# A change to a kernel

A Trainium2 kernel in raw Bass. Each change is traced through the code before it is run; then its result is given, and at the end why.

## The inputs

From the reference program:

~~~python
D_MODEL = 1024
BATCH = 1
SEQ = 1024
DEPTH = 1
HG_HEADS = 4
HG_DK = 128
HG_DV = 128
HG_WIDTH = HG_HEADS * HG_DK
HG_CHUNK = 64
DA_HEADS = 4
DA_HEAD = 64
DA_VDIM = 2 * DA_HEAD
DA_QK_WIDTH = DA_HEADS * 2 * DA_HEAD
DA_WIDTH = DA_HEADS * DA_VDIM
Q_BLOCK = 128
ROPE_THETA = 10000.0
N_GROUPS = 4
EXPERTS_PER_GROUP = 8
N_EXPERTS = N_GROUPS * EXPERTS_PER_GROUP
TOP_K = 2
D_FF_EXPERT = 512
MOE_BLOCK = 128
EPS = 1e-6
IN_COLS = 4 * HG_WIDTH + 2 * DA_QK_WIDTH + DA_WIDTH + 2 * D_MODEL
HEAD_DIM = 64
MIX_WIDTH = D_MODEL
A_HEADS = (MIX_WIDTH // 2) // HEAD_DIM
A_KV_HEADS = 2
A_GROUP = A_HEADS // A_KV_HEADS
B_HEADS = (MIX_WIDTH // 2) // HEAD_DIM
WINDOW = 128
BLOCK = 128
D_FF = 4 * D_MODEL
A_Q_W = A_HEADS * HEAD_DIM
A_KV_W = A_KV_HEADS * HEAD_DIM
B_W = B_HEADS * HEAD_DIM
IN_SPLITS = tuple(np.cumsum([A_Q_W, A_KV_W, A_KV_W, B_W, B_W, B_W]).tolist())
IN_WIDTH = A_Q_W + 2 * A_KV_W + 3 * B_W + B_HEADS
_drawn_inputs = setup_inputs
def setup_inputs(seed=0):
    out = dict(first_inputs(seed))
    for name, value in second_inputs(seed + 1).items():
        if name != "x":
            out[name + "_2"] = value
    return out
def setup_inputs(seed=0):
    import zlib
    import numpy as np
    out = dict(_drawn_inputs(seed))
    spreads = {}
    factors = {'hg_out_norm': 3.116,
     'b_router_group': 3.491,
     'attn_norm_g_2': 5.658,
     'q_norm_a_2': 8.0,
     'k_norm_a_2': 8.0,
     'sink_logits_2': 193.978,
     'q_norm_b_2': 8.0,
     'k_norm_b_2': 8.0,
     'mlp_norm_g_2': 3.506}
    for name, (base, spread) in spreads.items():
        noise = np.random.default_rng([zlib.crc32(name.encode()), seed]).standard_normal(out[name].shape)
        drawn = base * np.exp(spread * noise) if base else spread * noise
        out[name] = __import__('jax').numpy.asarray(drawn.astype(out[name].dtype))
    for name, factor in factors.items():
        out[name] = (out[name] * factor).astype(out[name].dtype)
    return out
~~~

## The kernel

This version passes the check below. Parts that the changes do not touch are left out, as marked.

~~~python
from contextlib import ExitStack
import math
import numpy as np
import concourse.bass as bass
import concourse.mybir as mybir
from concourse.alu_op_type import AluOpType as ALU
ACT = mybir.ActivationFunctionType
AX = mybir.AxisListType
F32, F32R, BF16, I32 = mybir.dt.float32, mybir.dt.float32r, mybir.dt.bfloat16, mybir.dt.int32
P = 128
S, D = 1024, 1024
NT, ND = S // P, D // P
# ... lines 13 to 17 left out
DA_H, DA_D = 4, 64
# ... lines 19 to 26 left out
HD, AH, AKV, BH = 64, 8, 2, 8
# ... lines 28 to 49 left out
    def at(self, name, kb, shape, dt=F32):
# ... lines 51 to 61 left out
        at = self.mem.at
# ... lines 63 to 73 left out
    def sem(self, name):
        self.nsem += 1
        self.sems.append(self.nc.alloc_semaphore(name=f"{name}_{self.nsem}"))
        return self.sems[-1]
# ... lines 78 to 87 left out
class FirstColumns:
    BETWEEN = 3
    def __init__(self, v, w, cols, gain, raw_kb, hi_kb, lo_kb, gain_kb, small_kb, ready, free, link_name):
        at, sem = v.mem.at, v.sem
# ... lines 92 to 97 left out
        self.hi_done, self.lo_done = sem("first_hi_done"), sem("first_lo_done")
# ... lines 99 to 109 left out
    def high(self, act, ks):
        for k in ks:
            act.wait_ge(self.landed[k // 4], 16)
            act.activation(self.hi[:, k, :], self.raw_of(k), ACT.Copy).then_inc(self.hi_done, 1)
    def low(self, dve, ks):
        for k in ks:
            dve.wait_ge(self.hi_done, k + 1)
            dve.tensor_tensor(self.lo[:, k, :], self.raw_of(k), self.hi[:, k, :].bitcast(F32), ALU.subtract).then_inc(self.lo_done, 1)
# ... lines 118 to 125 left out
    def act_high(self, act, t):
        for h in range(2):
            act.wait_ge(self.turned, 2 * t + h + 1)
            act.activation(self.part(self.v.act_hi, t, h), self.turned_part(t, h), ACT.Copy).then_inc(self.act_hi_done, 1)
# ... lines 130 to 159 left out
    def multiply(self, pe, t):
# ... lines 161 to 165 left out
        for k in range(ND):
            if t == 0:
                pe.wait_ge(self.lo_done, k + 1)
# ... lines 169 to 180 left out
class FirstOfInput(FirstColumns):
# ... lines 182 to 220 left out
    def vector(self, dve):
        _, then = chain(dve, self.link)
        self.norm(dve, then, 0, self.xs(0))
        self.low(dve, range(ND // 2))
        self.act_low(dve, 0)
        self.low(dve, range(ND // 2, ND))
# ... lines 227 to 239 left out
        at = v.mem.at
# ... lines 241 to 277 left out
        _, then = chain(dve, self.link)
# ... lines 279 to 295 left out
class Tile:
    def __init__(self, kind, parts, cols, act, k, first, last, b0=0):
        self.kind, self.parts, self.cols, self.act, self.k = kind, parts, cols, act, k
        self.first, self.last, self.b0 = first, last, b0
        self.after = None
        self.units = NT if kind == "nat" else 2 * (cols // P)
class Ring:
    def __init__(self, v):
        self.v = v
        self.landed = [v.sem(f"w_landed{i}") for i in range(RING)]
        self.hi_done, self.lo_done = v.sem("w_hi_done"), v.sem("w_lo_done")
    def load_first(self, sp, tiles):
        for i in range(RING):
            (ap, c0, c1), = tiles[i].parts
            sp.dma_start(self.v.w_raw[:, i, c0:c1], ap).then_inc(self.landed[i], 16)
    def high_first(self, act):
        for i in range(RING):
            act.wait_ge(self.landed[i], 16)
            act.activation(self.v.w_hi[:, i, :], self.v.w_raw[:, i, :], ACT.Copy).then_inc(self.hi_done, 1)
    def low_first(self, pool):
        for i in range(RING):
            pool.wait_ge(self.hi_done, i + 1)
            pool.tensor_tensor(self.v.w_lo[:, i, :], self.v.w_raw[:, i, :], self.v.w_hi[:, i, :].bitcast(F32), ALU.subtract).then_inc(self.lo_done, 1)
# ... lines 319 to 321 left out
class LastColumns:
    def __init__(self, v, w, gain, act, raw_kb, hi_kb, lo_kb, gain_kb, junk_kb, xs_kb, start, free, freed, xs=4, junk_dt=F32):
        at, sem = v.mem.at, v.sem
# ... lines 325 to 333 left out
        self.hi_done, self.lo_done = sem("last_hi_done"), sem("last_lo_done")
# ... lines 335 to 343 left out
    def high(self, act):
        for k in range(ND):
            act.wait_ge(self.landed[k // 4], 16)
            act.activation(self.hi[:, k, :], self.raw[:, k, :], ACT.Copy).then_inc(self.hi_done, 1)
    def low(self, pool):
        for k in range(ND):
            pool.wait_ge(self.hi_done, k + 1)
            pool.tensor_tensor(self.lo[:, k, :], self.raw[:, k, :], self.hi[:, k, :].bitcast(F32), ALU.subtract).then_inc(self.lo_done, 1)
    def multiply(self, pe, t):
# ... lines 353 to 359 left out
        for k in range(ND):
            if t == 0:
                pe.wait_ge(self.lo_done, k + 1)
# ... lines 363 to 403 left out
def dense_stage(v, tiles, dve_program, act_steps=None, act_after=None, sp_before=None, sp_steps=None, sems=None, prelude=None, tail=None, ring=None, head=None):
    nc, sem = v.nc, v.sem
    started = RING if ring else 0
    ring = ring or Ring(v)
    landed, hi_done, lo_done, used = ring.landed, ring.hi_done, ring.lo_done, sem("w_used")
# ... lines 409 to 411 left out
    with nc.Block() as block:
        @block.sync
        def _(sp):
            def load(sp, i):
                if i >= RING:
                    sp.wait_ge(lo_done, i - RING + 1)
                for ap, c0, c1 in turns[i][0].parts:
# ... lines 419 to 433 left out
        for i, (tile, units, n) in enumerate(turns):
            count[i % RING] += 16 * len(tile.parts)
# ... lines 436 to 442 left out
        def _(act):
            def high(act, i):
# ... lines 445 to 448 left out
                act.activation(v.w_hi[:, i % RING, :cols], v.w_raw[:, i % RING, :cols], ACT.Copy).then_inc(hi_done, 1)
# ... lines 450 to 463 left out
        def _(pool):
            def low(pool, i):
                cols = turns[i][0].cols
                pool.wait_ge(hi_done, i + 1)
                pool.tensor_tensor(v.w_lo[:, i % RING, :cols], v.w_raw[:, i % RING, :cols],
                                   v.w_hi[:, i % RING, :cols].bitcast(F32), ALU.subtract).then_inc(lo_done, 1)
            if head:
                head.gpsimd(pool)
            for i in range(started, len(turns)):
                low(pool, i)
# ... lines 474 to 485 left out
        def _(pe):
# ... lines 487 to 496 left out
            for i, (tile, units, n) in enumerate(turns):
                pe.wait_ge(lo_done, i + 1)
# ... lines 499 to 530 left out
class Heads:
    def __init__(self, v, name, dst, heads, at_kb):
        at, sem = v.mem.at, v.sem
        self.dst, self.h = dst, heads
        self.sq = at(name + "_sq", at_kb, [P, heads * HD])
        self.ss = at(name + "_ss", at_kb + 2, [P, NT, heads])
        self.rt = at(name + "_rt", at_kb + 2.25, [P, NT, heads])
        self.r = at(name + "_r", at_kb + 2.5, [P, NT, heads])
        self.tmp = at(name + "_tmp", at_kb + 2.75, [P, NT, heads])
# ... lines 540 to 578 left out
    at = v.mem.at
# ... lines 580 to 587 left out
GATE_BLOCKS, HG_BLOCKS = 2 * ND, ND
BLOCK_MM = 3 * ND
class GateColumns:
    def __init__(self, v):
        at, sem = v.mem.at, v.sem
# ... lines 593 to 599 left out
        self.hi_done, self.lo_done = sem("gate_hi_done"), sem("gate_lo_done")
        self.ready, self.read = sem("gate_ready"), sem("gate_read")
        self.stored = [sem(f"gate_stored{i}") for i in range(2)]
        self.drop_to = 2 * HG_BLOCKS + 12
    def raw_of(self, b):
        return (self.raw[b % 2] if b else self.raw_first)[:, :, :]
    def bank_of(self, n):
        if n < 2 * HG_BLOCKS:
            return (1, 5)[n % 2]
        return (7, 1)[n % 2] if n < self.drop_to else 7
    def read_before(self, n):
        same = [m for m in range(n) if self.bank_of(m) == self.bank_of(n) and (m < 2 * HG_BLOCKS) == (n < 2 * HG_BLOCKS)]
        return same[-1] + 1 if same else 0
    def load(self, sp, b):
        if b >= 2:
            sp.wait_ge(self.lo_done, b - 1)
        c = COL["gate_hg"] + b * P
        sp.dma_start(self.raw_of(b), self.v.d["w_in"][:, c:c + P].rearrange("(k p) c -> p k c", p=P)).then_inc(self.landed[b % 2], 16)
    def high(self, act, b):
# ... lines 619 to 621 left out
        act.activation(self.hi[b % 2][:, :, :], self.raw_of(b), ACT.Copy).then_inc(self.hi_done, 1)
    def low(self, pool, b):
        pool.wait_ge(self.hi_done, b + 1)
        pool.tensor_tensor(self.lo[b % 2][:, :, :], self.raw_of(b), self.hi[b % 2][:, :, :].bitcast(F32), ALU.subtract).then_inc(self.lo_done, 1)
    def matmuls(self, pe):
        v = self.v
        for n in range(2 * GATE_BLOCKS):
            b, half = divmod(n, 2)
            t = slice(half * N, half * N + N)
            pe.wait_ge(self.lo_done, b + 1)
# ... lines 632 to 644 left out
    def keep(self, act, n):
# ... lines 646 to 648 left out
        act.activation(self.staged[:, n % 2, :], self.v.bank[self.bank_of(n)][:, :], ACT.Copy).then_inc(self.read, 1)
# ... lines 650 to 653 left out
def project1_stage(v):
    nc, at, sem, d = v.nc, v.mem.at, v.sem, v.d
# ... lines 656 to 674 left out
    v.gates = GateColumns(v)
# ... lines 676 to 720 left out
    def dve_program(dve):
        done, then = chain(dve, link)
# ... lines 723 to 728 left out
        def norm(name, heads, gain, before, meanwhile=None):
            n = 8 * index[name]
            for t in range(NT) if n else ():
                dve.wait_ge(ready, n + t + 1)
                heads.take(dve, then, v.bank[t][:, :], t, free)
            dve.wait_ge(free, n + NT)
            for t in range(NT):
                heads.stat(dve, then, t)
            heads.mean(dve)
            heads.inverse(dve, then)
            for t in range(NT):
                heads.scale(dve, then, t, gains[:, gain, :])
                rotate(dve, done, then, heads.dst(t), cos[:, t, :], sin[:, t, :], rot, turned_in)
# ... lines 742 to 754 left out
def hgrn_stage(v):
    nc, at, sem, d = v.nc, v.mem.at, v.sem, v.d
    gates = v.gates
# ... lines 758 to 789 left out
    with nc.Block() as block:
        @block.sync
        def _(sp):
# ... lines 793 to 797 left out
            for b in range(HG_BLOCKS):
                gates.load(sp, b + 2)
                if b == HG_BLOCKS - 2:
# ... lines 801 to 805 left out
        def _(act):
# ... lines 807 to 817 left out
            def rows(h):
                for half in range(2):
# ... lines 820 to 823 left out
                    act.activation(k_rows[:, 4 * half:4 * half + 4, :],
                                   v.bank[0][:, :].rearrange("p (t c) -> p t c", t=4), ACT.Copy).then_inc(rows_done, 1)
# ... lines 826 to 880 left out
        def _(pool):
            pool.memset(scT[:, :, :, :], 0.0).then_inc(zero, 1)
            gates.low(pool, 0)
            gates.low(pool, 1)
            for h in range(HG_H):
                gates.low(pool, h + 2)
                pool.wait_ge(ops, 4 * h + 2)
                pool.dma_start(by_tile(v.hqT[:, h, :]), d["hog"][:, h * HG_D:(h + 1) * HG_D].rearrange("(t p) c -> p t c", p=P)).then_inc(hog_in[h], 16)
            gates.low(pool, 6)
            gates.low(pool, 7)
# ... lines 891 to 1001 left out
        def _(pe):
            v.gate_matmuls = gates.matmuls(pe)
            done = [0]
            def fill(n):
                for _ in range(n):
                    next(v.gate_matmuls)
                done[0] += n
            def chunk_rows(c):
                return slice(c % 2 * CHUNK, c % 2 * CHUNK + CHUNK)
            def out_of(c):
                return v.bank[6 + c // 8][chunk_rows(c), c // 2 % 4 * P:(c // 2 % 4 + 1) * P]
            for h in range(HG_H):
                hc = slice(h * P, (h + 1) * P)
                fill(FILL[h][0])
                pe.wait_ge(ops, 4 * h + 3)
                if h:
                    pe.wait_ge(scT_done, h)
                for c in range(NCH):
                    t = slice(c * CHUNK, (c + 1) * CHUNK)
                    mm = pe.matmul(v.bank[4][chunk_rows(c), c // 2 * CHUNK:(c // 2 + 1) * CHUNK],
                                   k_rel[:, t], q_rel[:, t], start=True, stop=True)
                mm.then_inc(scores, 1)
                pe.wait_ge(ops, 4 * h + 4)
                for half in range(2):
                    if h or half:
                        pe.wait_ge(rows_done, 2 * h + half)
                    for t in range(4):
                        tt = 4 * half + t
                        mm = pe.transpose(v.bank[0][:, t * P:(t + 1) * P], k_end[:, tt * P:(tt + 1) * P], v.ident[:, :])
                    mm.then_inc(tr_done, 1)
                for half in range(2):
                    fill(FILL[h][1 + half])
                    n = 2 * h + half
                    pe.wait_ge(rows_done, n + 1)
                    if n:
                        pe.wait_ge(state_done, 8 * n)
                    for c in range(8 * half, 8 * half + 8):
                        r = chunk_rows(c)
                        mm = pe.matmul(own_sum(c), k_rows[r, c // 2, :], v.hv[r, c // 2, hc], start=True, stop=True)
                    mm.then_inc(u_done, 1)
                pe.wait_ge(scT_done, h + 1)
                for half in range(2):
                    fill(FILL[h][3 + half])
                    if h:
                        pe.wait_ge(o_gated, 2 * h - 1 + half)
                    mine = range(8 * half, 8 * half + 8)
                    for tt in range(4 * half, 4 * half + 4):
                        pair = (2 * tt, 2 * tt + 1)
                        for c in pair:
                            r = chunk_rows(c)
                            pe.matmul(out_of(c), scT[r, h % 2, tt, :], v.hv[r, tt, hc], start=True, stop=(c == 0))
                        for c in pair:
                            if c:
                                pe.wait_ge(state_done, NCH * h + c)
                                mm = pe.matmul(out_of(c), q_dec[h % 2][:, c * CHUNK:(c + 1) * CHUNK], st[:, c - 1, :], start=False, stop=True)
                    mm.then_inc(o_done, 1)
            fill(2 * HG_BLOCKS * BLOCK_MM - done[0])
def split_scores(pe, v, pair, q_hi, k_hi, q_both, k_both, nk):
    for c0 in range(0, nk, N):
        c = slice(c0, min(c0 + N, nk))
        pe.matmul(pair[:, c], q_hi, k_hi[:, c], start=True, stop=False)
        mm = pe.matmul(pair[:, c], q_both, k_both[:, c], start=False, stop=(c.stop < nk))
    return pe.matmul(pair[:, nk - P:nk], v.ident_bf[:, :], v.mask_bf[:, :], start=False, stop=True)
def diff_attention_stage(v):
    nc, at, sem, d = v.nc, v.mem.at, v.sem, v.d
    gates = v.gates
    dv = at("dv_rows", FREE, [P, NT, DA_W])
    aT = at("aT", FREE + 16, [P, 2, S])
    q_at = (FREE + 24, FREE + 96)
    q_dup = [at(f"q_dup{i}", q_at[i], [P, 2, DA_H, P], F32R) for i in range(2)]
    q_lo = [at(f"q_lo{i}", q_at[i] + 4, [P, 2, DA_H, P], F32R) for i in range(2)]
    o = at("o_da", FREE + 32, [P, NT, DA_W])
    v.o_da = o
    k_both = at("k_both", FREE + 48, [P, 2, DA_H, S], F32R)
    probs = at("probs", FREE + 80, [P, 2, 2, S])
    small = FREE + 104
    lam = at("lam", small, [P, 4])
    nmax, sums, inv, coef = (at(n, small + 0.125 + 0.125 * i, [P, 4, 2]) for i, n in enumerate(("nmax", "sums", "inv", "coef")))
    ssum, root, itmp = (at(f"oda_{i}", small + 0.625 + 0.125 * i, [P, NT, DA_H]) for i in range(3))
    junk = at("junk", small + 1, [P, 2 * DA_D])
    v.da_rinv = at("da_rinv", CONST + 6, [P, NT, DA_H])
    v.out_gains = at("out_gains", CONST + 6.125, [P, 2])
# ... lines 1084 to 1090 stand in the diff
    turned_low, turned_high, low_read, high_read = sem("turned_low"), sem("turned_high"), sem("low_read"), sem("high_read")
    weighed, weigh_read, squared = sem("weighed"), sem("weigh_read"), sem("squared")
    sum_done, root_done = sem("sum_done"), sem("root_done")
    units = [(i, h) for i in range(NT) for h in range(DA_H)]
    n_units = len(units)
    highs = np.cumsum([0] + [int(i >= 4) for i, _ in units]).tolist()
    LOW, HIGH = v.bank[4], v.bank[5]
    SIDES = (1, 0)
    FIRST_FILL, FILL = 16, (20, 20, 18, 14, 9, 6, 4, 1)
    fills = [(FILL[i] // 2, FILL[i] - FILL[i] // 2) for i, _ in units]
    FIRST = 2 * HG_BLOCKS
    total = np.cumsum([FIRST_FILL] + [x for pair in fills for x in pair]).tolist()
    full_at = [next(j for j, n in enumerate(total) if n >= BLOCK_MM * (m + 1)) for m in range(FIRST)]
    parts = {(p, f): [FIRST + m for m in range(FIRST) if full_at[m] == 1 + 2 * p + f] for p in range(n_units) for f in range(2)}
    done_by = [parts[p, 0] + parts[p, 1] for p in range(n_units)]
    def half_rows(a):
        return slice(a * DA_D, (a + 1) * DA_D)
    def prepares(p):
        i, h = units[p]
        return i + 1 if h == 1 and i + 1 < NT else None
    with nc.Block() as block:
        @block.sync
        def _(sp):
            sp.dma_start(lam_in[:, :, :], d["da_lambda"].rearrange("(o a) c -> o a c", o=1).broadcast_to([P, 4, DA_D])).then_inc(lam_loaded, 16)
            with nc.allow_non_contiguous_dma("gains by partition"):
                sp.dma_start(v.out_gains[:, 0:1], d["hg_out_norm"].rearrange("o p -> p o")).then_inc(lam_loaded, 16)
                sp.dma_start(v.out_gains[:, 1:2], d["da_out_norm"].rearrange("o p -> p o")).then_inc(lam_loaded, 16)
            for t in range(NT):
                sp.dma_start(dv[:, t, :], d["dv"][t * P:(t + 1) * P, :]).then_inc(dv_in[t], 16)
            gates.load(sp, HG_BLOCKS + 2)
            for p, (i, h) in enumerate(units):
                t = i + 2 if h == 2 else 1
                if p == 0 or h == 2 and t < NT:
                    sp.wait_ge(tr_ready, 2 * t)
                    sp.dma_start(v.dq_rows[:, :], d["dq"][t * P:(t + 1) * P, :]).then_inc(v.rows_in, 16)
                    sp.dma_start(v.dk_rows[:, :], d["dk"][t * P:(t + 1) * P, :]).then_inc(v.rows_in, 16)
                for n in done_by[p]:
                    if n % 2 == 0 and n // 2 + 3 < GATE_BLOCKS:
                        gates.load(sp, n // 2 + 3)
                    gates.store(sp, n)
        def tile_of(x, t):
            return x[:, :, t * P:(t + 1) * P]
        def heads(bank, r):
            return bank[r, :].rearrange("p (h t) -> p h t", h=DA_H)
        def out_of(p):
            return v.bank[6][:, p % 2 * P:p % 2 * P + P]
        @block.scalar
        def _(act):
# ... lines 1139 to 1147 stand in the diff
                    act.activation(tile_of(k_both[r, a], t), heads(HIGH, r), ACT.Copy).then_inc(k_high, 1)
            def turn_out(p):
                act.wait_ge(turned_low, p + 1)
                if p >= 2:
                    act.wait_ge(weighed, p - 1)
                c = min((units[p][0] + 1) * P, N)
                act.activation(aT[:, p % 2, :c], LOW[:, :c], ACT.Copy).then_inc(low_read, 1)
            def out(p):
                i, h = units[p]
                act.wait_ge(weighed, p + 1)
                act.wait_ge(mixed, p + 1)
                if p == 0:
                    act.wait_ge(v.hg_kept, 16 * HG_H)
                if p:
                    act.wait_ge(squared, p)
                x, scale = out_of(p), inv[:, p % 4, 0:1]
                act.activation(junk[:, :], x, ACT.Square, scale=scale, accum_out=ssum[:, i, h:h + 1]).then_inc(squared, 1)
                act.activation(o[:, i, h * P:(h + 1) * P], x, ACT.Copy, scale=scale).then_inc(weigh_read, 1)
            def gate_columns(p, f):
                for n in parts[p, f]:
                    gates.keep(act, n)
                    if n % 2 and n // 2 + 2 < GATE_BLOCKS:
                        gates.high(act, n // 2 + 2)
            prepare(0)
            act.wait_ge(lam_dot, 1)
            act.activation(lam[:, 0:2], lam[:, 0:2], ACT.Exp).then_inc(lam_exp, 1)
            for p, (i, h) in enumerate(units):
                nk = (i + 1) * P
                for j, a in enumerate(SIDES):
                    act.wait_ge(maxed, 2 * p + j + 1)
                    if p >= 2:
                        act.wait_ge(mixed, p - 1)
                        if a == 0:
                            act.wait_ge(turned_low, p - 1)
                            if highs[p - 1]:
                                act.wait_ge(turned_high, highs[p - 1])
                    act.activation(probs[:, p % 2, a, :nk], v.pair[a][:, :nk], ACT.Exp, bias=nmax[:, p % 4, a:a + 1],
                                   accum_out=sums[:, p % 4, a:a + 1]).then_inc(exped, 1)
                    if a == SIDES[0]:
                        gate_columns(p, 0)
                if p >= 2:
                    turn_out(p - 2)
                if prepares(p):
                    prepare(prepares(p))
                gate_columns(p, 1)
                if p >= 3:
                    out(p - 3)
            turn_out(n_units - 2)
            out(n_units - 3)
            turn_out(n_units - 1)
            out(n_units - 2)
            out(n_units - 1)
            act.wait_ge(sum_done, 1)
            act.activation(root[:, :, :], ssum[:, :, :], ACT.Sqrt).then_inc(root_done, 1)
            for i in range(2):
                act.wait_ge(gates.stored[i], 16 * GATE_BLOCKS)
        @block.gpsimd
        def _(pool):
            for i in range(2):
# ... lines 1207 to 1219 stand in the diff
                dve.wait_ge(k_high, 2 * t + 2)
                for a in range(2):
                    r, other = half_rows(a), half_rows(1 - a)
                    dve.tensor_tensor(tile_of(k_both[other, a], t), heads(HIGH, r), tile_of(k_both[r, a], t).bitcast(F32), ALU.subtract).then_inc(k_low, 1)
            def mix(p):
                s, nk = p % 4, (units[p][0] + 1) * P
                dve.wait_ge(exped, 2 * p + 2)
                then(dve.reciprocal(inv[:, s, :], sums[:, s, :]))
                then(dve.scalar_tensor_tensor(out=coef[:, s, 0:1], in0=sums[:, s, 0:1], scalar=inv[:, s, 1:2], in1=lam[:, 3:4],
                                              op0=ALU.mult, op1=ALU.mult))
                a_ = probs[:, p % 2, 0, :nk]
                dve.scalar_tensor_tensor(out=a_, in0=probs[:, p % 2, 1, :nk], scalar=coef[:, s, 0:1],
                                         in1=a_, op0=ALU.mult, op1=ALU.add).then_inc(mixed, 1)
            def turn_out(p):
                nk = (units[p][0] + 1) * P
                if nk > N:
                    dve.wait_ge(turned_high, highs[p + 1])
                    if p >= 2:
                        dve.wait_ge(weighed, p - 1)
                    dve.tensor_copy(aT[:, p % 2, N:nk], HIGH[:, :nk - N]).then_inc(high_read, 1)
            dve.wait_ge(lam_loaded, 48)
            pairs = lam_in[:, :, :].rearrange("p (a b) c -> p a b c", b=2)
            then(dve.tensor_tensor(lam_pr[:, :, :], pairs[:, :, 0, :], pairs[:, :, 1, :], ALU.mult))
            then(dve.tensor_scalar(v.out_gains[:, 1:2], v.out_gains[:, 1:2], 1.0 - LAM_INIT, None, ALU.mult))
            dve.tensor_reduce(lam[:, 0:2], lam_pr[:, :, :], AX.X, ALU.add).then_inc(lam_dot, 1)
            prepare(0)
            dve.wait_ge(lam_exp, 1)
            then(dve.tensor_tensor(lam[:, 2:3], lam[:, 1:2], lam[:, 0:1], ALU.subtract))
            then(dve.tensor_scalar(lam[:, 3:4], lam[:, 2:3], -LAM_INIT, None, ALU.add))
            for p, (i, h) in enumerate(units):
                nk = (i + 1) * P
                for j, a in enumerate(SIDES):
                    dve.wait_ge(scored, 2 * p + j + 1)
                    dve.tensor_reduce(nmax[:, p % 4, a:a + 1], v.pair[a][:, :nk], AX.X, ALU.max, negate=True).then_inc(maxed, 1)
                if p >= 1:
                    mix(p - 1)
                if p >= 2:
                    turn_out(p - 2)
                if prepares(p):
                    prepare(prepares(p))
            mix(n_units - 1)
            turn_out(n_units - 2)
            turn_out(n_units - 1)
            dve.wait_ge(squared, n_units)
            dve.tensor_scalar(ssum[:, :, :], ssum[:, :, :], 1.0 / (2 * DA_D), EPS, ALU.mult, ALU.add).then_inc(sum_done, 1)
            dve.wait_ge(root_done, 1)
            inverse_root(dve, then, v.da_rinv[:, :, :], ssum[:, :, :], root[:, :, :], itmp[:, :, :])
        @block.tensor
        def _(pe):
            def fill(n):
                for _ in range(n):
                    next(v.gate_matmuls)
            def prepare(t):
                pe.wait_ge(v.rows_in, 32 * (t + 1))
                for bank, src in ((LOW, v.dq_rows), (HIGH, v.dk_rows)):
                    for h in range(DA_H):
                        mm = pe.transpose(bank[:, h * P:(h + 1) * P], src[:, h * P:(h + 1) * P], v.ident[:, :])
                    mm.then_inc(tr_ready, 1)
            def scores(p):
                i, h = units[p]
# ... lines 1280 to 1285 stand in the diff
                    pe.wait_ge(gates.read, gates.drop_to)
                for j, a in enumerate(SIDES):
                    if p:
                        pe.wait_ge(exped, 2 * (p - 1) + j + 1)
                    split_scores(pe, v, v.pair[a], q_dup[i % 2][:, a, h, :], k_both[:, a, h, :], q_lo[i % 2][:, a, h, :], k_both[:, a, h, :],
                                 (i + 1) * P).then_inc(scored, 1)
            def free_banks(p):
                if p >= 0:
                    pe.wait_ge(low_read, p + 1)
                    if highs[p + 1]:
                        pe.wait_ge(high_read, highs[p + 1])
            def turn(p):
                pe.wait_ge(mixed, p + 1)
                free_banks(p - 1)
                i = units[p][0]
                for j in range(i + 1):
                    bank, c = (LOW, HIGH)[j // 4], slice(j % 4 * P, (j % 4 + 1) * P)
                    mm = pe.transpose(bank[:, c], probs[:, p % 2, 0, j * P:(j + 1) * P], v.ident[:, :])
                    if j == min(i, 3):
                        mm.then_inc(turned_low, 1)
                if i >= 4:
                    mm.then_inc(turned_high, 1)
            def weigh(p):
                i, h = units[p]
                free_banks(p)
                if p:
                    pe.wait_ge(weigh_read, p)
                if h == 0:
                    pe.wait_ge(dv_in[i], 16)
                for j in range(i + 1):
                    mm = pe.matmul(out_of(p), aT[:, p % 2, j * P:(j + 1) * P], dv[:, j, h * P:(h + 1) * P],
                                   start=(j == 0), stop=(j == i))
                mm.then_inc(weighed, 1)
            prepare(0)
            fill(FIRST_FILL)
            for p in range(n_units):
                scores(p)
                fill(fills[p][0])
                t = prepares(p - 1) if p else None
                if t:
                    pe.wait_ge(q_low, 2 * t + 2)
                    pe.wait_ge(k_low, 2 * t + 2)
                if p >= 2:
                    turn(p - 2)
                if prepares(p):
                    free_banks(p - 2)
                    prepare(prepares(p))
                fill(fills[p][1])
                if p >= 3:
                    weigh(p - 3)
            turn(n_units - 2)
            weigh(n_units - 3)
            turn(n_units - 1)
            weigh(n_units - 2)
            weigh(n_units - 1)
def turn_rows(v, chunk, order=None, load=None, gains=None, scale=None):
    nc, sem = v.nc, v.sem
    order = order or [(t, h) for t in range(NT) for h in range(2)]
    turned, hi_done, lo_done = sem("turned"), sem("hi_done"), sem("lo_done")
    rows_in = [sem(f"turn_rows_in{t}") for t in range(NT)] if load else None
    scaled, link = sem("turn_scaled"), sem("turn_link")
    def part(x, n):
        t, h = order[n]
        return x[:, 4 * h:4 * h + 4, t * P:(t + 1) * P]
    def bank(n):
        return v.bank[n % 8].rearrange("p (c t) -> p c t", c=4)
    def sync(sp):
        if load:
            for t in range(NT):
                load(sp, t).then_inc(rows_in[t], 16)
    def scalar(act):
        for n in range(2 * NT):
            act.wait_ge(turned, n + 1)
            g = {} if gains is None else {"scale": gains[:, order[n][1]:order[n][1] + 1]}
            act.activation(part(v.act_hi, n), bank(n), ACT.Copy, **g).then_inc(hi_done, 1)
    def vector(dve):
        if scale:
            for t in range(2):
                scale(dve, t).then_inc(scaled, 1)
        for n in range(2 * NT):
# ... lines 1366 to 1369 left out
            if gains is None:
                dve.tensor_tensor(part(v.act_lo, n), bank(n), hi, ALU.subtract).then_inc(lo_done, 1)
            else:
                g = order[n][1]
                dve.scalar_tensor_tensor(out=part(v.act_lo, n), in0=bank(n), scalar=gains[:, g:g + 1], in1=hi,
                                         op0=ALU.mult, op1=ALU.subtract).then_inc(lo_done, 1)
    def tensor(pe):
        for n in range(2 * NT):
            t, h = order[n]
            if n >= 8:
                pe.wait_ge(lo_done, n - 7)
# ... lines 1381 to 1387 left out
    return Prelude(sync, scalar, vector, tensor, [(hi_done, 2 * NT), (lo_done, 2 * NT)])
def branch_stage(v):
    nc, at, sem, d = v.nc, v.mem.at, v.sem, v.d
# ... lines 1391 to 1426 left out
    def hi_part(g):
        def run(act_):
            for u in range(4):
                i = 4 * g + u
                act_.wait_ge(m_done, i + 1)
                act_.activation(v.mix_hi[:, 2 * g + u % 2, u // 2 * N:u // 2 * N + N], m[:, i % 2, :], ACT.Copy).then_inc(hi_done, 1)
# ... lines 1433 to 1436 left out
    def dve_program(dve):
        done, then = chain(dve, link)
        for g in range(D // W):
            for side in range(2):
                for u in range(4):
# ... lines 1442 to 1448 left out
                    if i >= 2:
                        dve.wait_ge(lo_done, i - 1)
# ... lines 1451 to 1453 left out
                    if i:
                        low(dve, i - 1)
        low(dve, 4 * (D // W) - 1)
# ... lines 1457 to 1461 left out
    lo_done = sem("mix_lo_done")
    for k in range(ND):
        tiles[n_branch + k].after = (lo_done, 4 * (k // 2) + 2 + k % 2 + 1)
    def load_x(sp):
        sp.wait_ge(lo_done, 4 * (D // W))
        sp.dma_start(v.xres[:, :, :], d["x"].rearrange("(t p) c -> p t c", p=P)).then_inc(x_in, 16)
    sp_steps[n_branch + ND - 1] = [load_x]
    def low(dve, i):
        g, u = i // 4, i % 4
        dve.wait_ge(hi_done, i + 1)
        c, t = 2 * g + u % 2, slice(u // 2 * N, u // 2 * N + N)
        dve.tensor_tensor(v.mix_lo[:, c, t], m[:, i % 2, :], v.mix_hi[:, c, t].bitcast(F32), ALU.subtract).then_inc(lo_done, 1)
# ... lines 1474 to 1485 left out
def router_rows(v, last):
    at, sem, d = v.mem.at, v.sem, v.d
# ... lines 1488 to 1498 left out
    def sync(sp):
# ... lines 1500 to 1507 left out
        sp.wait_ge(last.lo_done, ND)
# ... lines 1509 to 1518 left out
    def scalar(act):
        def evacuate(t):
            for h in range(2):
# ... lines 1522 to 1524 left out
                act.activation(xT[:, t % 2, 4 * h:4 * h + 4, :], v.bank[last.turn_bank(t, h)].rearrange("p (c t) -> p c t", c=4),
                               ACT.Copy).then_inc(xT_done, 1)
# ... lines 1527 to 1532 left out
    def gpsimd(pool):
        last.low(pool)
    def vector(dve):
        _, then = chain(dve, link)
# ... lines 1537 to 1574 left out
    at, sem = v.mem.at, v.sem
# ... lines 1576 to 1589 left out
    nc, at, sem, d = v.nc, v.mem.at, v.sem, v.d
# ... lines 1591 to 1604 left out
    before = at("before", f + 57, [P, NT + 1, NE])
# ... lines 1606 to 1752 left out
def experts_stage(v):
    nc, at, sem, d = v.nc, v.mem.at, v.sem, v.d
# ... lines 1755 to 1774 left out
    hi_done, lo_done, w_used = sem("w_hi_done"), sem("w_lo_done"), sem("w_used")
# ... lines 1776 to 1782 left out
    with nc.Block(no_gpsimd_drain=True) as block:
        @block.sync
        def _(sp):
# ... lines 1786 to 1790 left out
            def block_loads(i, p, more):
                b = 2 * i + p
                e = expert(bass.ds(b, 1))
                for c in (6, 7):
                    sp.wait_ge(lo_done, PAIR * i + 6 * p + c - TILES + 1)
                    load(e, c, "w2")
                e = expert(bass.ds(b + 1, 1))
                for c in (8, 9):
                    sp.wait_ge(lo_done, PAIR * i + 6 * p + c - TILES + 1)
                    load(e, c, "w3")
                if more:
                    e = expert(bass.ds(b + 2, 1))
                    for c in (10, 11):
                        sp.wait_ge(lo_done, PAIR * i + 6 * p + c - TILES + 1)
# ... lines 1805 to 1810 left out
            for c in (10, 11):
                sp.wait_ge(lo_done, PAIR * n_loops + c - TILES + 1)
# ... lines 1813 to 1854 left out
        def _(act):
            n_loops = loops(act)
            def high(i, c):
# ... lines 1858 to 1860 left out
                act.activation(hi[c % SLOTS][:, :], raw[c % TILES][:, :], ACT.Copy).then_inc(hi_done, 1)
            def x_high(p, count):
                for h in range(2):
                    act.wait_ge(x_turned, count + h + 1)
                    act.activation(xT[p][0][:, 4 * h:4 * h + 4, :], b_x[h].rearrange("p (k t) -> p k t", t=P), ACT.Copy).then_inc(x_hi, 1)
# ... lines 1866 to 1868 left out
            def h_high(b):
                act.wait_ge(h_turned, b + 1)
                act.activation(hidT[0][:, :, :], b_hT[:, :].rearrange("p (k t) -> p k t", t=P), ACT.Copy).then_inc(hidT_hi, 1)
            def y_copy(p, i, n_used):
                act.wait_ge(w_used, n_used)
                act.wait_ge(y_out[p], 16 * i + 16)
                for h in range(2):
                    act.activation(y[p][:, h * N:(h + 1) * N], b_y[h][:, :], ACT.Copy).then_inc(y_read, 1)
# ... lines 1877 to 1889 left out
            for c in range(2):
                act.wait_ge(landed[c], 16)
                act.activation(hi[c][:, :], raw[c][:, :], ACT.Copy).then_inc(hi_done, 1)
            x_high(0, 0)
            for c in range(2, 4):
                act.wait_ge(landed[c], 16)
                act.activation(hi[c][:, :], raw[c][:, :], ACT.Copy).then_inc(hi_done, 1)
            act.wait_ge(w_used, 1)
            act.wait_ge(landed[4], 16)
            act.activation(hi[0][:, :], raw[4][:, :], ACT.Copy).then_inc(hi_done, 1)
# ... lines 1900 to 1913 left out
        def _(dve):
            n_loops = loops(dve)
            def low(i, c):
                dve.wait_ge(hi_done, PAIR * i + c + 1)
                dve.tensor_tensor(lo[c % SLOTS][:, :], raw[c % TILES][:, :], hi[c % SLOTS][:, :].bitcast(F32), ALU.subtract).then_inc(lo_done, 1)
# ... lines 1919 to 1931 left out
            def plain_block(i, p, more):
                b, c = 2 * i + p, 6 * p
                low(i, c + 5)
                low(i, c + 6)
                times(b, PAIR * i + c + 4)
                low(i, c + 7)
                h_low(b)
                low(i, c + 8)
                low(i, c + 9)
                low(i, c + 10)
# ... lines 1942 to 1945 left out
            for c in range(2):
                low(0, c)
            x_low(0, 0)
            for c in range(2, 4):
                low(0, c)
            low(0, 4)
# ... lines 1952 to 1958 left out
            low(n_loops, 11)
            h_low(b)
            dve.wait_ge(w_used, PAIR * n_loops + 12)
            head.low(dve, range(ND))
        @block.tensor
        def _(pe):
# ... lines 1965 to 1975 left out
            def up(i, c, p, bank):
                half = c % 2
                pe.wait_ge(lo_done, PAIR * i + c + 1)
# ... lines 1979 to 1988 left out
            def down(i, c):
                half = c % 2
                pe.wait_ge(lo_done, PAIR * i + c + 1)
# ... lines 1992 to 2040 left out
    at = v.mem.at
# ... lines 2042 to 2055 left out
def project2_stage(v):
    nc, at, sem, d = v.nc, v.mem.at, v.sem, v.d
# ... lines 2058 to 2068 left out
    def heads_of(name, dst, heads):
        return Heads(v, name, dst, heads, CONST + 4)
    plain = "p (h d) -> p h d"
    heads = {"kva": heads_of("ka", lambda t: v.kvf[:, t, 0:AKV * HD].rearrange(plain, d=HD), AKV),
# ... lines 2073 to 2098 left out
    for name, h in heads.items():
        steps.setdefault(8 * index[name] + (4 if name == "kva" else 6), []).append(h.root)
    def keep_qa(act, t):
        return act.activation(v.qa[:, t, :].rearrange("p (a g d) -> p g a d", g=AKV, d=HD), v.bank[t % 2].rearrange("p (g a d) -> p g a d", g=AKV, d=HD),
                              ACT.Copy)
    head.copy = keep_qa
    def dve_program(dve):
        done, then = chain(dve, link)
# ... lines 2107 to 2110 left out
        for t in range(NT):
            heads["qa"].stat(dve, then, t)
        heads["qa"].mean(dve)
# ... lines 2114 to 2124 left out
        then(dve.scalar_tensor_tensor(out=dif[:, :, :], in0=u[:, :, :], scalar=-1.0, in1=e[:, :, :], op0=ALU.add, op1=ALU.subtract))
# ... lines 2126 to 2130 left out
        for i, name in ((1, "qa"), (0, "kva"), (2, "qb"), (3, "kb")):
            h, g = heads[name], index[name]
# ... lines 2133 to 2177 left out
def attention2_stage(v):
    nc, at, sem, d = v.nc, v.mem.at, v.sem, v.d
# ... lines 2180 to 2191 left out
    HALF = AH // AKV
# ... lines 2193 to 2207 left out
    n_units = len(units)
# ... lines 2209 to 2211 left out
    LOW, HIGH = v.bank[4], v.bank[5]
# ... lines 2213 to 2215 left out
        before = min(7, starts[t] - starts[t - 1])
# ... lines 2217 to 2224 left out
    def prepares(p):
        return at_unit.get(p)
    def staged(t, step):
        return (LOW, HIGH) if t or step == 2 else ((v.bank[1], v.bank[3]), (v.bank[6], v.bank[7]))[step]
# ... lines 2229 to 2239 left out
    with nc.Block() as block:
# ... lines 2241 to 2244 left out
        def _(act):
            def prepare(t, step):
                for b, bank in enumerate(staged(t, step)):
                    act.wait_ge(tr_ready, turned_upto(t, step) + b + 1)
                    heads = slice(4 * b, 4 * b + 4)
                    if step == 0:
                        moves = ((q_hi[t % 2][0:BAUG, heads, :], bank, slice(0, BAUG)), (q_both[t % 2][TOP, heads, :], bank, TOP))
                    elif step == 1:
                        moves = ((k_hi[0:BAUG, heads, tile(t)], bank, slice(0, BAUG)), (k_both[BOTTOM, heads, tile(t)], bank, TOP))
# ... lines 2254 to 2257 left out
                    for dst, src, r in moves:
                        act.activation(dst, blocks(src, r), ACT.Copy).then_inc(prep_act, 1)
            def turn_out(p):
# ... lines 2261 to 2264 left out
                act.activation(aT[:, p % 2, :c], LOW[:, :c], ACT.Copy).then_inc(low_read, 1)
# ... lines 2266 to 2268 left out
            for p, u in enumerate(units):
# ... lines 2270 to 2286 left out
                if prepares(p):
                    prepare(*prepares(p))
            for p in (n_units - 2, n_units - 1):
                turn_out(p)
        @block.vector
        def _(dve):
            done, then = chain(dve, link)
            def prepare(t, step):
                for b, bank in enumerate(staged(t, step)):
                    heads = slice(4 * b, 4 * b + 4)
                    if step < 2:
                        dve.wait_ge(prep_act, prepared(t, step)[0] - 2 + 2 * b)
                    if step == 0:
                        lo, hi = q_both[t % 2][BOTTOM, heads, :], q_both[t % 2][TOP, heads, :]
                    elif step == 1:
                        lo, hi = k_both[TOP, heads, tile(t)], k_hi[TOP, heads, tile(t)]
# ... lines 2303 to 2347 left out
            for p, u in enumerate(units):
# ... lines 2349 to 2372 left out
                if prepares(p):
                    prepare(*prepares(p))
                if p >= 3:
                    out(p - 3)
            turn_out(n_units - 2)
            out(n_units - 3)
            turn_out(n_units - 1)
            out(n_units - 2)
            out(n_units - 1)
        @block.tensor
        def _(pe):
# ... lines 2384 to 2386 left out
            def prepare(t, step):
                for b, bank in enumerate(staged(t, step)):
                    if step < 2:
                        src, n = (v.qb, v.kb)[step], BAUG
                        parts = [src[:, t, 4 * b + a, :] for a in range(4)]
                    elif b == 0:
                        n, parts = P, [v.qa[:, t, a * P:(a + 1) * P] for a in range(HALF)]
                    else:
                        n, parts = P, [v.kvf[:, t, 0:P]]
                    for a, x in enumerate(parts):
# ... lines 2397 to 2427 left out
            def turn(p):
# ... lines 2429 to 2431 left out
                for c in range(0, u.width, P):
                    bank = (LOW, HIGH)[c // N]
# ... lines 2434 to 2453 left out
            for p in range(n_units):
# ... lines 2455 to 2462 left out
                in_banks = prepares(p - 1) or in_banks
# ... lines 2464 to 2468 left out
                if prepares(p):
                    free_banks(p - 2)
                    prepare(*prepares(p))
                if p >= 3:
                    weigh(p - 3)
            turn(n_units - 2)
            weigh(n_units - 3)
            turn(n_units - 1)
            weigh(n_units - 2)
            weigh(n_units - 1)
def output2_stage(v):
    sem, d = v.sem, v.d
# ... lines 2481 to 2497 left out
class Rounds:
# ... lines 2499 to 2505 left out
        at, sem, d = v.mem.at, v.sem, v.d
# ... lines 2507 to 2608 left out
    def b_high(self, act, q):
# ... lines 2610 to 2616 left out
        act.activation(self.b[q % self.RING][:, :, 0, :], self.b_source(q), ACT.Copy).then_inc(self.b_hi, 1)
    def a_high(self, act, q):
# ... lines 2619 to 2629 left out
        act.activation(self.a[q % self.RING][:, :, 0, :], self.a_source(q), ACT.Copy).then_inc(self.a_hi, 1)
# ... lines 2631 to 2671 left out
def mlp_rows(v, last, ready):
    sem = v.sem
# ... lines 2674 to 2684 left out
    def scalar(act):
        def copy(t):
            for h in range(2):
                act.wait_ge(last.turned, 2 * t + h + 1)
                act.activation(part(w.x, t, h), bank(t, h), ACT.Copy).then_inc(made, 1)
        last.high(act)
        for t in range(NT):
# ... lines 2692 to 2694 left out
            if t == 4:
                act.wait_ge(last.lo_done, ND)
# ... lines 2697 to 2703 left out
    def gpsimd(pool):
        last.low(pool)
    def vector(dve):
        _, then = chain(dve, sem("dve_link"))
        for t in range(NT):
            last.add(dve, t)
            last.norm(dve, then, t)
            if t == 5:
                dve.wait_ge(last.lo_done, ND)
# ... lines 2713 to 2725 left out
def mlp_stage(v):
# ... lines 2727 to 2732 left out
        at = 2 * p + 4 - (w.up(r) and p >= 5)
# ... lines 2734 to 2740 left out
    with nc.Block() as block:
# ... lines 2742 to 2762 left out
        def _(act):
            def copy(g):
# ... lines 2765 to 2768 left out
                for h in range(2):
                    act.wait_ge(w.ready, 4 * g + 2 * h + 2)
                    dst = hidden(w.C[p], h) if w.up(r) else w.total(p, h)
                    act.activation(dst, w.banks(g, h), ACT.Copy).then_inc(w.copied, 1)
# ... lines 2773 to 3014 left out
~~~

## The check

Each version is built for the chip and then run in the instruction-level simulator with its race detector on. The run must end, and the outputs must be finite and agree with the reference within bounds. A version can fail by a data race, a semaphore race, a deadlock, NaN or inf, wrong values, a read of memory that it has not written, or a refusal by the build. The simulator fills memory that was never written with NaN and refuses most reads of bytes that still belong to an earlier tile. The race detector takes semaphore waits and drains, with what follows from them, as order. Queue order serves between TensorE's matmuls and transposes, except in the row-tile case below; on another engine it does not order a compute instruction's write after an earlier compute instruction's read, whatever the distance. It also counts as data races, when nothing orders them, two engines on one PSUM bank and 32-partition quadrant, reads included; two matmuls from different row tiles of one tiling mode into one bank and quadrant; and two Pool instructions in which different Q7 cores both read or both write the same 16 partitions, the cores being counted from each operand's start partition. A wait on an engine's compute instruction covers its earlier compute instructions. Most reads of SBUF or PSUM bytes last written under another tensor's name are refused, padding included.

## Change 1, to the kernel above

~~~diff
--- before.py
+++ after.py
@@ -1084,7 +1084,7 @@
     lam_in = at("lam_in", FREE + 106, [P, 4, DA_D])
     lam_pr = at("lam_pr", CONST + 6.25, [P, 2, DA_D])
     link, lam_loaded, lam_dot, lam_exp = sem("dve_link"), sem("lam_loaded"), sem("lam_dot"), sem("lam_exp")
-    q_zero = sem("q_lo_zero")
+    q_zero, q_twice = sem("q_lo_zero"), sem("q_twice")
     tr_ready, q_split, k_high, q_low, k_low = sem("tr_ready"), sem("q_hi"), sem("k_hi"), sem("q_lo"), sem("k_lo")
     dv_in = [sem(f"dv_in{t}") for t in range(NT)]
     scored, maxed, exped, mixed = sem("scored"), sem("maxed"), sem("exped"), sem("mixed")
@@ -1139,9 +1139,8 @@
             def prepare(t):
                 act.wait_ge(tr_ready, 2 * t + 1)
                 for a in range(2):
-                    r, other = half_rows(a), half_rows(1 - a)
+                    r = half_rows(a)
                     act.activation(q_dup[t % 2][r, a, :, :], heads(LOW, r), ACT.Copy).then_inc(q_split, 1)
-                    act.activation(q_dup[t % 2][other, a, :, :], heads(LOW, r), ACT.Copy).then_inc(q_split, 1)
                 act.wait_ge(tr_ready, 2 * t + 2)
                 for a in range(2):
                     r = half_rows(a)
@@ -1207,13 +1206,31 @@
                 for a in range(2):
                     pool.memset(q_lo[i][half_rows(1 - a), a, :, :].bitcast(F32), 0.0).then_inc(q_zero, 1)
                     pool.wait_ge(q_zero, 2 * i + a + 1)
-            for b in range(HG_BLOCKS, GATE_BLOCKS):
+            def twice(t):
+                for a in range(2):
+                    r, other = half_rows(a), half_rows(1 - a)
+                    pool.wait_ge(q_split, 2 * t + a + 1)
+                    pool.tensor_copy(q_dup[t % 2][other, a, :, :], q_dup[t % 2][r, a, :, :].bitcast(F32)).then_inc(q_twice, 1)
+                    pool.wait_ge(q_twice, 2 * t + a + 1)
+            def lows(p, f):
+                for n in parts[p, f]:
+                    if n % 2 and n // 2 + 2 < GATE_BLOCKS:
+                        gates.low(pool, n // 2 + 2)
+                        pool.wait_ge(gates.lo_done, n // 2 + 3)
+            twice(0)
+            for b in range(HG_BLOCKS, HG_BLOCKS + 2):
                 gates.low(pool, b)
+            pool.wait_ge(gates.lo_done, HG_BLOCKS + 2)
+            for p in range(n_units):
+                lows(p, 0)
+                if prepares(p):
+                    twice(prepares(p))
+                lows(p, 1)
         @block.vector
         def _(dve):
             done, then = chain(dve, link)
             def prepare(t):
-                dve.wait_ge(q_split, 4 * t + 4)
+                dve.wait_ge(q_split, 2 * t + 2)
                 for a in range(2):
                     r = half_rows(a)
                     dve.tensor_tensor(q_lo[t % 2][r, a, :, :], heads(LOW, r), q_dup[t % 2][r, a, :, :].bitcast(F32), ALU.subtract).then_inc(q_low, 1)
@@ -1280,6 +1297,7 @@
                 if h == 0:
                     pe.wait_ge(q_low, 2 * i + 2)
                     pe.wait_ge(k_low, 2 * i + 2)
+                    pe.wait_ge(q_twice, 2 * i + 2)
                 if h == 0 and i < 2:
                     pe.wait_ge(q_zero, 2 * i + 2)
                 if i == 4 and h == 0:
~~~

### Trace

1. The diff, hunk by hunk.
- Hunk 1 adds the semaphore `q_twice`.
- Hunk 2 drops ScalarE's second copy of LOW (bank 4) into `q_dup[t % 2][other, a]`; `q_split` rises 2 per tile, not 4.
- Hunk 3 adds, on Pool, `twice(t)` (SBUF copy from `q_dup[r, a]` to `q_dup[other, a]`, 64 partitions, raises `q_twice`) and `lows(p, f)`. It spreads `gates.low` for b = 8..15 over the unit loop, with waits on `gates.lo_done`. VectorE's `q_split` wait becomes `2 * t + 2`.
- Hunk 4 adds `pe.wait_ge(q_twice, 2 * i + 2)` in `scores` at h == 0.

2. Counts of `q_split`. ScalarE's `prepare(t)` runs for t = 0, then for `prepares(p)` at p = 1, 5, ..., 25, giving t = 1..7. After tile t the count is 2t+2: 2, 4, ..., 16. VectorE waits for 2t+2 and reads `q_dup[r, a]` for both a, so both writes are covered. Pool waits for 1, 2 at t = 0, then 7, 8 at t = 3, then 15, 16 at t = 7. Only ScalarE increments it, so each value names one instruction. `q_twice` likewise reaches 2t+2, and PE waits for 2, 4, ..., 16. No other wait on `q_split` is printed.

3. Who reads the removed bytes? `split_scores` takes `q_dup[i % 2][:, a, h, :]` over 128 partitions. The `other` half is now written by `twice(i)`, under the same name, and `pe.wait_ge(q_twice, 2 * i + 2)` precedes the first read. The `r` half is covered through `q_low` (VectorE waited on `q_split`) and again through Pool's wait.

4. Are the values the same? Before, ScalarE wrote both halves as `F32R` from one PSUM source. Now the second half is a copy of the first, already written as `F32R`. Whatever rounding that write applies, applying it to an already rounded value changes nothing. `q_lo` still subtracts the `r` half.

5. Legality. Both operands of `pool.tensor_copy` are in SBUF. The Trainium skill, "PSUM — Partial Sum Buffer", bars GpSimd from PSUM, and the copy avoids it by reading `q_dup` in place of LOW. Pool already writes `F32R`-side operands in the same form: `pool.tensor_tensor(self.lo[b % 2]..., ...bitcast(F32), ALU.subtract)`. New is the partition shift: a = 0 reads 0..63 and writes 64..127, a = 1 the reverse. Both starts are multiples of 32. Whether a Pool copy may start its input and output on different partitions, the Trainium skill does not say; the printed lines give no refusal, and this stays an open risk.

6. Does `twice(t)` overwrite a slot that PE still reads? Slot t % 2 was last read by `scores` of tile t-2, last unit p' = 4(t-2)+3. `twice(t)` waits for `q_split` 2t+1, raised by ScalarE in `prepare(t)` at p = 4(t-1)+1. Earlier in that trip ScalarE ran `act.wait_ge(maxed, 2 * p + j + 1)`; VectorE raised `maxed` after `dve.wait_ge(scored, 2 * p + j + 1)`. For t = 2: p = 5, `scored` at 12 covers unit 3. For t = 7: p = 25 covers unit 23. The chain of waits closes the write-after-read.

7. VectorE and Pool run side by side after `q_split`. VectorE reads `q_dup[r, a]` and writes `q_lo`; Pool reads `q_dup[r, a]` and writes `q_dup[other, a]`. At a = 0 Pool writes partitions 64..127 of column block 0, while VectorE and ScalarE touch 64..127 only in block 1. The bytes are disjoint, and the shared access is read against read in SBUF.

8. Pool against Pool. The Trainium skill, "GPSIMD Engine Reference", warns that consecutive Pool instructions are no barrier between Q7 cores. A 64-partition operand starting at 64 is counted from core 0, while `gates.low` over 128 partitions gives those rows to cores 4..7. So every neighbour pair needs a wait. The order is:
- memsets, each followed by its `q_zero` wait;
- `twice(0)`, each copy followed by `pool.wait_ge(q_twice, 2 * t + a + 1)`;
- `low(8)`, `low(9)`, both full-width with the same cores, then `pool.wait_ge(gates.lo_done, HG_BLOCKS + 2)` = 10;
- each later `low(b)`, b = n // 2 + 2, followed by a wait for n // 2 + 3 = b + 1.

`lo_done` stands at 8 after the earlier stage (lows 0..7), so `low(b)` brings it to b + 1. Each wait names the instruction just issued.

9. Are all lows still issued, in order? `FIRST` = 16, `BLOCK_MM` = 24, n = 16 + m is full at 24(m+1) matmuls. Odd n with n // 2 + 2 < 16 are 17..27, giving b = 10..15. The totals run 16, 26, 36, ..., 96 (p = 3), 176 (p = 7), 248, 304, 340, 364, 380, 384 = 16 × 24. The first, n = 16, is full at 26, index 1, part (0, 0), so none falls outside `parts`. The odd ones land at:
- n = 17 (48): 56, part (1, 1), b = 10;
- n = 19 (96): part (3, 1), b = 11;
- n = 21 (144): 146, part (6, 0), b = 12;
- n = 23 (192): 194, part (8, 1), b = 13;
- n = 25 (240): 248, part (11, 1), b = 14;
- n = 27 (288): 290, part (14, 1), b = 15.

`lo_done` ends at 16 as before.

10. Can Pool's new order block PE? Pool's sequence is lows(p, 0), twice, lows(p, 1). ScalarE's is `gate_columns(p, 0)`, `prepare`, `gate_columns(p, 1)`, and `gates.high` runs under the same condition. Each Pool wait is met by the matching ScalarE step in the same order, so Pool never waits on a later ScalarE step than its counterpart. On PE, block b's first matmul waits for `lo_done` b + 1 and is number 48(b-8)+1. For b = 10 that is 97, in fill (4, 0); `low(10)` follows `twice(1)`, both at p = 1. For b = 12 it is 193, in (8, 1); `twice(2)` at p = 5 and `low(12)` at (6, 0) come before. For b = 15 it is 337, in (19, 1), against (14, 1). `twice(t)` at p = 4t-3 is needed at p = 4t.

11. The start. `twice(0)` now stands before `low(8)`, which the first fill needs. PE runs `prepare(0)` before `fill(FIRST_FILL)`, and ScalarE's `prepare(0)` is its first work, waiting only on `tr_ready`. `low(8)` and `low(9)` wait for `hi_done` 9 and 10. This stage's ScalarE issues highs only from b = 10, so highs 8 and 9 must come earlier; those lines are left out. `low(9)` precedes `twice(1)`, and block 9 starts at matmul 49, in (1, 1). No cycle forms. The waits inside `gates.high` are also left out.

12. Weighing. The counts agree, the lows are complete, and no wait cycle shows. The riskiest new access is the partition-shifted Pool copy into `q_dup[t % 2][other, a]`. Its readers are closed by `pe.wait_ge(q_twice, 2 * i + 2)`, its Pool neighbours by the self-waits of step 8, and earlier PE reads by the chain of step 6. The remaining doubt is a refusal of that copy at build. The forecast is a pass.

Verdict before the run: it passes the check (chance of passing: 80 in 100).

### Result

The version passed the check. It also gave the right result on a Trainium2 chip.

## Why change 1 passed

A near version failed with a data race:

~~~text
RaceCondition: Serialization hazard (Pool instruction with Q7 core 0 reading SBUF partitions 64-79 then Pool instruction with Q7 core 4 reading SBUF partitions 64-79): the earlier instruction is Pool instruction #76 and engine Pool is only synchronized with Pool instructions through #74 when the current instruction issues; two Q7 cores both reading, or both writing, the same 16 SBUF partitions at the same time can corrupt data and hang the Pool engine (seen on trn2 hardware). Make the Pool engine wait for the earlier instruction's completion before it issues the current one.
Earlier instruction:
[cut]
~~~

From that version to this one:

~~~diff
--- before.py
+++ after.py
@@ -1212,11 +1212,14 @@
                     pool.wait_ge(q_split, 2 * t + a + 1)
                     pool.tensor_copy(q_dup[t % 2][other, a, :, :], q_dup[t % 2][r, a, :, :].bitcast(F32)).then_inc(q_twice, 1)
+                    pool.wait_ge(q_twice, 2 * t + a + 1)
             def lows(p, f):
                 for n in parts[p, f]:
                     if n % 2 and n // 2 + 2 < GATE_BLOCKS:
                         gates.low(pool, n // 2 + 2)
+                        pool.wait_ge(gates.lo_done, n // 2 + 3)
             twice(0)
             for b in range(HG_BLOCKS, HG_BLOCKS + 2):
                 gates.low(pool, b)
+            pool.wait_ge(gates.lo_done, HG_BLOCKS + 2)
             for p in range(n_units):
                 lows(p, 0)
~~~

The weak place is Pool against Pool. In `twice`, the a = 1 copy reads `q_dup[r, a]` on partitions 64..127, and cores are counted from the operand's start, so core 0 reads 64-79. The 128-partition `gates.low` reads those partitions with core 4. The message forbids two Q7 cores both reading, or both writing, the same 16 partitions without a wait.

It names core 0, then core 4, on 64-79, with Pool synchronized only through #74 while #76 was earlier. The likely pair is the a = 1 copy of a `twice` and the `gates.low` after it; the later instruction is cut.

`pool.wait_ge(q_twice, 2 * t + a + 1)` closes that order. The reverse order, a low and then a copy, is closed by `pool.wait_ge(gates.lo_done, n // 2 + 3)` and `pool.wait_ge(gates.lo_done, HG_BLOCKS + 2)`; dropping those alone was not run. The old back-to-back lows needed no wait, since each partition kept its core.

On trn2 this has been seen to corrupt data and hang the engine, as the message says; no chip run of the near version is shown.

The trace in hindsight. Step 8 decided it: it set the 64-partition copy's core 0 against the full-width lows' cores 4..7 and found a self-wait after each copy, after `low(9)` and after each later low. Its sentence "So every neighbour pair needs a wait" is too broad: `low(8)` and `low(9)` keep the same cores, as its own list says, and the a = 0 and a = 1 copies of one `twice` read different halves and write different halves, so neither pair falls under the rule. Step 1 is loose too: of b = 8..15 only 10..15 are spread over the unit loop, while 8 and 9 stand before it, as steps 8 and 9 have it. The counts recount: `lo_done` 8 at entry and 16 at the end, totals 56, 96, 146, 194, 248, 290, block starts 97, 193, 337.

Step 5 left the partition-shifted Pool copy open; the build accepted it and the chip run gave the right result. Step 11 and its claim that no cycle forms rested on left-out lines for highs 8 and 9 and for the waits in `gates.high`, and step 10's claim that each Pool wait is met by the matching ScalarE step rested on those waits too; the run ended, so no deadlock arose.

To carry over. When a Pool instruction whose operand starts at partition 64 is added next to 128-partition Pool instructions, map cores from each operand's start partition. Check that Pool waits on the earlier instruction's semaphore in both orders, for read-read and write-write pairs too.
